# A change to a kernel

A Trainium2 kernel in raw Bass. Each change is traced through the code before it is run; then its result is given, and at the end why.

## The inputs

From the reference program:

~~~python
D_MODEL = 1024
BATCH = 1
SEQ = 512
DEPTH = 2
GRID_W = 64
CTX_LEN = 256
EPS = 1e-6
F_GROUPS = 4
F_GROUP_DIM = D_MODEL // 16
F_WIDTH = F_GROUPS * F_GROUP_DIM
M_HEADS = 4
M_HEAD_DIM = 3 * D_MODEL // 32
M_WIDTH = M_HEADS * M_HEAD_DIM
M_CHUNK = 64
K_CONV = 5
A_HEADS = 4
A_NOPE = 64
A_ROPE = 32
A_V = 3 * D_MODEL // 32
A_WIDTH = A_HEADS * A_V
Q_LORA = D_MODEL // 4
KV_LORA = D_MODEL // 8
Q_BLOCK = 128
ROPE_THETA = 10000.0
MLP_HIDDEN = 4 * D_MODEL
IN_WIDTHS = (F_WIDTH, M_WIDTH, M_WIDTH, M_WIDTH, M_WIDTH, 4 * M_HEADS, Q_LORA, KV_LORA, A_ROPE)
IN_WIDTH = F_WIDTH + 4 * M_WIDTH + 4 * M_HEADS + Q_LORA + KV_LORA + A_ROPE
MIX_WIDTH = F_WIDTH + M_WIDTH + A_WIDTH
HEAD_DIM = 64
A_Q_HEADS = 8
A_KV_HEADS = 2
B_GROUPS = ((128, 1), (512, 4), (2048, 16))
B_HEADS = 4
N_B = len(B_GROUPS)
D_FF = 4 * D_MODEL
A_Q_W = A_Q_HEADS * HEAD_DIM
A_KV_W = A_KV_HEADS * HEAD_DIM
B_W = B_HEADS * HEAD_DIM
IN_W = sum(IN_SIZES)
_drawn_inputs = setup_inputs
def setup_inputs(seed=0):
    out = dict(first_inputs(seed))
    for name, value in second_inputs(seed + 1).items():
        if name != "x":
            out[name + "_2"] = value
    return out
def setup_inputs(seed=0):
    import zlib
    import numpy as np
    out = dict(_drawn_inputs(seed))
    spreads = {}
    factors = {'g_norm1': 8.0,
     'g_norm2': 4.667,
     'g_mlstm': 8.0,
     'g_q_norm': 8.0,
     'g_kv_norm': 8.0,
     'g_final': 3.007,
     'g_mix_2': 4.308,
     'q_norm_a_2': 8.0,
     'k_norm_a_2': 8.0,
     'q_norm_b_2': 8.0,
     'k_norm_b_2': 8.0}
    for name, (base, spread) in spreads.items():
        noise = np.random.default_rng([zlib.crc32(name.encode()), seed]).standard_normal(out[name].shape)
        drawn = base * np.exp(spread * noise) if base else spread * noise
        out[name] = __import__('jax').numpy.asarray(drawn.astype(out[name].dtype))
    for name, factor in factors.items():
        out[name] = (out[name] * factor).astype(out[name].dtype)
    return out
~~~

## The kernel

This version passes the check below. Parts that the changes do not touch are left out, as marked.

~~~python
from contextlib import ExitStack, contextmanager
import concourse.bass as bass
from concourse import mybir
P = 128
D = 1024
KC = D // P
S = 512
C = 256
T_ALL = S + C
NT = S // P
NTC = T_ALL // P
EPS = 1e-6
MH, MD = 4, 96
NOPE, ROPE, AV = 64, 32, 96
# ... lines 15 to 17 left out
TILE = 2048
# ... lines 19 to 21 left out
PCOLS = 128
NEG = -1e30
PB, PG1, PG2, PGQ, PGKV, PBI, PBF, PCONV, PGM = 0, 48, 56, 64, 66, 67, 68, 69, 109
PQA, PKA, PQB = 64, 65, 66
# ... lines 26 to 31 stand in the diff
F32R = mybir.dt.float32r
ALU = mybir.AluOpType
ACT = mybir.ActivationFunctionType
AX = mybir.AxisListType
class Tally:
    def __init__(self, engine, name, per_pass):
        self.e, self.name, self.per_pass = engine, name, per_pass
        self.count, self.frames, self.tile, self.path = {}, [], 0, ()
    def _value(self, key):
        value = self.count.get(key, 0)
        for i, per in self.frames:
            if per.get(key):
                value = value + i * per[key]
        return value
    def next(self, key, k=1):
        self.count[key] = self.count.get(key, 0) + k
        return self._value(key)
    def now(self, key, more=0):
        return self._value(key) + more
    @contextmanager
    def loop(self, n, name):
        where = (self.name, *self.path, name)
        per = self.per_pass.get(where, {})
        start = dict(self.count)
        tile = self.tile
        with self.e.Fori(0, n) as i:
            self.frames.append((i, per))
            self.path = (*self.path, name)
            yield i
            self.path = self.path[:-1]
            self.frames.pop()
        assert (self.tile - tile) % 2 == 0, where
        step = {k: v - start.get(k, 0) for k, v in self.count.items() if v != start.get(k, 0)}
        assert per in ({}, step), where
        self.per_pass[where] = step
        for k, v in step.items():
            self.count[k] += (n - 1) * v
def segments(n):
    return [(0, S)] if n == S else [(0, S), (S, n)]
def program(nc, io, per_pass):
    with ExitStack() as ctx:
        def sb(name, shape, dt=F32):
            return ctx.enter_context(nc.sbuf_tensor(name, shape, dt))
        def sem(name):
            return ctx.enter_context(nc.semaphore(name))
# ... lines 77 to 83 left out
        raw = [sb(f"raw{i}", [P, TILE]) for i in range(2)]
        arena = sb("arena", [P, ARENA])
        ident = sb("ident", [P, P])
        ones = sb("ones", [P, P])
        prm = sb("prm", [P, PCOLS])
        cact = sb("cact", [P, 4, KC, 2])
        mod = sb("mod", [P, 48, 2])
        gain = sb("gain", [P, 2, KC, 2])
        gfin = sb("gfin", [P, KC])
        eps = sb("eps", [P, 1])
        small = sb("small", [P, 80])
        mxg = sb("mxg", [P, 32])
        pp = [ctx.enter_context(nc.psum_tensor(f"pair{i}", [P, PAIR_COLS], F32)) for i in range(4)]
# ... lines 97 to 100 left out
        def area(off, *shape, parts=P):
            n = 1
            for s in shape:
                n *= s
            assert off + n <= ARENA, (off, shape)
            v = arena[0:parts, off:off + n]
            if len(shape) == 2:
                v = v.rearrange("p (a b) -> p a b", b=shape[1])
            if len(shape) == 3:
                v = v.rearrange("p (a b c) -> p a b c", b=shape[1], c=shape[2])
            return v
        raw_in = [sem(f"raw_in{i}") for i in range(2)]
        w_hi_done = sem("w_hi_done")
        w_lo_done = sem("w_lo_done")
# ... lines 115 to 117 left out
        pair_free = [sem(f"pair_free{i}") for i in range(4)]
        phase = sem("phase_done")
        phase_seen = sem("phase_seen")
# ... lines 121 to 123 left out
        const_in = {n: sem(f"const_in_{n}") for n in ("start", "fourier", "mla", "gqa", "dilated", "prm")}
        mod_in = [sem(f"mod_in{i}") for i in range(MOD_FIRST)]
        mod_used = sem("mod_used")
        act_dve = sem("act_dve")
# ... lines 128 to 130 left out
        dve_pe = sem("dve_pe")
# ... lines 132 to 149 left out
        head_w = sem("head_weights_in")
        out_done = sem("out_done")
        x_in = sem("x_in")
        x_done = sem("x_chunk_final")
# ... lines 154 to 159 stand in the diff
        maxt_sb = sem("max_rows_in_sbuf")
        st_ready = sem("scores_t_ready")
        st_probs = sem("probs_t_in_sbuf")
        st_used = sem("probs_t_used")
        st_free = sem("outputs_read")
        dl_scores = sem("dilated_scores")
        dl_unit_free = sem("dilated_unit_free")
        dl_max = sem("dilated_maxima")
        dl_shift = sem("dilated_shift_ready")
        dl_masked = sem("dilated_scores_masked")
# ... lines 170 to 180 stand in the diff
        n_r = area(3 * T_ALL, T_ALL)
        n_t = [area((4 + i) * T_ALL, T_ALL) for i in range(2)]
        n_f = [area((6 + i) * T_ALL, T_ALL) for i in range(2)]
        m_r = [area((8 + i) * T_ALL, T_ALL) for i in range(2)]
# ... lines 185 to 191 left out
        g_negm = area(0, T_ALL, parts=36)
# ... lines 193 to 259 left out
        d_y = [x[:, 2 * i:2 * i + 2, S:T_ALL] for i in range(2)]
        d_sum, d_res = x[:, 4:6, S:T_ALL], x[:, 6:8, S:T_ALL]
        d_mx = [mxg[:, 8 * i:8 * i + 8].rearrange("p (a b) -> p a b", b=2) for i in range(3)]
        gate = [area(i * KC * S, KC, S) for i in range(2)]
# ... lines 264 to 269 stand in the diff
        c_ss = small[:, 56:62]
        c_rr = small[:, 62:68]
        def head_units(n_q, q, k, v, scale, dv, chunks_ctx, p, pt, y):
            out = []
            for i in range(n_q):
# ... lines 275 to 277 left out
                out.append(dict(
                    s=[(q[:, i * P:(i + 1) * P], k[:, a:b], a, b) for a, b in keys], lo=lo, hi=hi, scale=scale,
# ... lines 280 to 314 left out
        def dil_mask(n):
            at, k = ((0, 448), (448, 448), (896, P), (896 + P, P))[n]
# ... lines 317 to 334 left out
        def decay_parts(j, d, ctx_q):
            cols, diag = spans(j, d, ctx_q)
            out = []
            for lo, hi in cols:
                if diag is None or not lo <= diag < hi:
                    out.append((negm_b[d], lo, hi))
                    continue
# ... lines 342 to 344 left out
                if diag + P < hi:
                    out.append((negm_b[d], diag + P, hi))
            return out
        S_PAIR = (1, 0, 1, 0, 1, 0)
# ... lines 349 to 367 stand in the diff
            sp.dma_start(io["out"], x[:, :, 0:S]).then_inc(out_done, 16)
            sp.wait_ge(out_done, 16)
        @block.tensor
        def _(pe):
            t = Tally(pe, "pe", per_pass)
            pe.sem_inc(tile_used, 2)
            pe.sem_inc(mod_used, MOD_FIRST)
            pe.sem_inc(pv_done, 2)
            pe.sem_inc(st_used, 3)
            pe.sem_inc(dl_used, 3)
            def barrier():
                pe.drain().then_inc(phase, 1)
                pe.wait_ge(phase, t.next(phase, 4))
                pe.sem_inc(phase_seen, 1)
            def take_pair(p):
                pe.wait_ge(pair_free[p], t.next(pair_free[p]))
            def pair_read(p):
                pe.wait_ge(pair_free[p], t.now(pair_free[p], 1))
            def tile():
                slot = t.tile % 2
                t.tile += 1
                pe.wait_ge(w_lo_done, t.next("w_pe") + 2)
# ... lines 390 to 392 left out
            def feature_job(w, kc, rows, c0, m, width, rhs, n, p, signal, k_wait=None):
# ... lines 394 to 403 left out
            def plain_job(p, parts, signal):
                take_pair(p)
                for out, a, b, first, last in parts:
                    mm = pe.matmul(out, a, b, start=first, stop=last)
                mm.then_inc(signal, 1)
            U, H = (u_hi, u_lo), (h_hi, h_lo)
            def token_job(w, c0, m, width, toks, p, signal):
                take_pair(p)
                for at, tok in toks:
                    for k in range(KC):
                        for i, (a, b) in enumerate(passes(H, w)):
# ... lines 415 to 447 stand in the diff
                j = 0
                for _ in range(tiles):
                    w = tile()
# ... lines 451 to 453 left out
                    for c in range(per_tile):
                        feature_job(w, kc, rows, c * P, P, c_wide, U, n, j % 2,
                                    tile_used if c == per_tile - 1 else job_dve)
                        j += 1
            def mlp_group(n, layer, i, first_group):
# ... lines 459 to 463 left out
                for half in range(2):
                    w = tile()
                    for c in range(4):
                        first = (lambda k: pe.wait_ge(hid_lo, t.next(hid_lo) + 2)) if half == 0 and c == 0 else None
                        feature_job(w, 4, P, c * P, P, 512, U, n, c % 2, tile_used if c == 3 else job_dve, first)
# ... lines 469 to 475 stand in the diff
                    mlp_group(n, layer, i + 1, False)
                mlp_group(n, layer, HID // GRP - 1, False)
            def fourier(n):
                w = tile()
                for c in range(2):
                    feature_job(w, KC, P, c * P, P, 256, H, n, c, tile_used if c else job_act,
# ... lines 482 to 487 stand in the diff
                    tok = slice(i * P, (i + 1) * P)
                    plain_job(i % 2, [(pp[i % 2][:, c * 256:(c + 1) * 256], f_pf[:, c, tok], f_b, True, True)
                                      for c in range(2)], job_dve)
                pair_read(0)
                pair_read(1)
                for c in range(2):
                    cols = [slice(c * 256 + a * P, c * 256 + (a + 1) * P) for a in range(2)]
                    parts = [(pp[c][:, 0:S], f_v[:, i, cols[a]], f_c[:, a, i, :], i + a == 0, i == NT - 1 and a == 1)
                             for i in range(NT) for a in range(2)]
                    if n > S:
                        parts += [(pp[c][:, S:n], f_v[:, NT + i, cols[a]], f_cc[:, a, i, :], i + a == 0, i + a == 2)
                                  for i in range(2) for a in range(2)]
                    plain_job(c, parts, job_act)
                out_proj(2, P, n, 1, 8, 1024)
            def mlstm(n):
# ... lines 503 to 512 left out
                pe.wait_ge(dve_pe, t.next(dve_pe))
# ... lines 514 to 523 left out
                def turn_output():
                    pe.wait_ge(dve_pe, t.next(dve_pe))
# ... lines 526 to 530 left out
                for h in range(MH):
                    for d in range(2):
                        pe.wait_ge(dve_pe, t.next(dve_pe))
# ... lines 534 to 541 left out
                    pe.wait_ge(dve_pe, t.next(dve_pe, 2))
                    def scores(j):
                        p = S_PAIR[j]
                        key = slice(258 + j * P, 258 + (j + 1) * P) if j < NT else slice((j - NT) * P, (j - NT + 1) * P)
                        parts = [(pp[p][:, 0:S], co[1][:, key], co[0][:, 258:258 + S], True, True)]
# ... lines 547 to 550 left out
                    for j in range(NTC):
# ... lines 552 to 555 left out
                        for d in range(2):
                            pe.wait_ge(weighted, t.next(weighted))
                            for lo, hi in spans(j, d, ctx_q)[0]:
                                for at in range(lo, hi, P):
                                    i = at // P
                                    col = i * 97 if i < NT else S + (i - NT) * 97
                                    first = j == i == 0 or j == i == NT
# ... lines 563 to 568 left out
                pe.wait_ge(dve_pe, t.next(dve_pe))
                out_proj(MH, MD, n, 2, 4, 512)
            def attend(units):
                m = len(units)
                for k in steps(units):
# ... lines 574 to 588 left out
                    if 0 <= k - 3 < m:
                        u = units[k - 3]
                        pe.wait_ge(y_done, t.next(y_done))
                        if u["yt"]:
                            width, col = u["yt"]
# ... lines 594 to 604 left out
            def mla(n):
# ... lines 606 to 620 left out
                for h in range(MH):
# ... lines 622 to 629 left out
                    for i in range(NTC):
                        at = i * AV if i < 3 else S + (i - 3) * AV
# ... lines 632 to 727 left out
            def dilated():
# ... lines 729 to 736 left out
                def scores(n, b, by_key):
# ... lines 738 to 742 left out
                    first = True
                    for at, width, c, w in dil_blocks(n):
                        for fixed, window in ((hi[0], hi[1]), (lo[0], hi[1]), (hi[0], lo[1])):
                            for hh in range(2):
                                rows = slice(64 * hh, 64 * hh + 64)
# ... lines 748 to 750 left out
                            first = False
# ... lines 752 to 757 left out
                def turn(b):
                    pe.wait_ge(dl_max, t.next(dl_max))
                    take_unit(b)
                    for a in range(2):
                        for c in range(NT):
                            mm = pe.transpose(dil_unit(b)[0:2, a, c * P:(c + 1) * P], d_mx[a][:, c, :], ident[:])
                    mm.then_inc(dl_scores, 1)
                def by_key(n, b):
# ... lines 766 to 769 left out
                    parts = [(at, width, d_nat[:, w]) for at, width, _, w in dil_blocks(n)] if n < 2 else [(0, S, d_res)]
                    for at, width, shift in parts:
                        for hh in range(2):
                            rows = slice(64 * hh, 64 * hh + 2)
# ... lines 774 to 867 left out
                    for c in range(2):
                        feature_job(w, KC, P, c * P, P, 256, H, S, c, tile_used if c else job_dve)
            barrier()
            first_mod()
# ... lines 872 to 877 stand in the diff
                norm(n)
                mlp(n, layer)
            norm(S)
            for layer in range(2, 4):
                norm(S)
# ... lines 883 to 885 left out
                norm(S)
# ... lines 887 to 889 left out
        def _(act):
            t = Tally(act, "act", per_pass)
            for p in range(4):
                act.sem_inc(pair_free[p], 1)
            act.sem_inc(st_probs, 2)
            def barrier():
                act.drain().then_inc(phase, 1)
                act.wait_ge(phase, t.next(phase, 4))
                act.sem_inc(phase_seen, 1)
            def finish(ins, *signals):
                ins.then_inc(own_act, 1)
                act.wait_ge(own_act, t.next(own_act))
                for s in signals:
                    act.sem_inc(s, 1)
            def split():
                slot = t.tile % 2
                t.tile += 1
                act.wait_ge(raw_in[slot], t.next(raw_in[slot], 16))
                act.wait_ge(tile_used, t.next("split"))
                act.activation(w_hi[slot][:], raw[slot][:], ACT.Copy).then_inc(w_hi_done, 1)
            def job(last=False):
                if last:
                    act.wait_ge(tile_used, t.now("split", 1))
                else:
                    act.wait_ge(job_act, t.next(job_act))
            def rsqrt_mean(out, psum, width, p, to=act_dve):
                finish(act.activation(out, psum, ACT.Ln, bias=eps[0:out.shape[0], 0:1], scale=1.0 / width),
                       *([pair_free[p]] if p is not None else []))
# ... lines 918 to 936 stand in the diff
                act.activation(n_sq[j % 2][:, 0:n], x[:, j, 0:n], ACT.Square).then_inc(act_dve, 1)
            def norm(n, which=None, fresh=False, early=None):
                if fresh:
                    for j in range(KC):
                        square(j, n)
                barrier()
                if early:
                    early()
                job()
                if which is None:
                    rsqrt_mean(n_r[:, 0:n], pp[0][:, 0:n], D, 0)
                    return
                finish(act.activation(n_r[:, 0:n], pp[0][:, 0:n], ACT.Ln, bias=eps[:, 0:1], scale=1.0 / D), pair_free[0])
                finish(act.activation(n_r[:, 0:n], n_r[:, 0:n], ACT.Exp, scale=-0.5), act_dve, act_pool)
                for j in range(KC):
                    if j % 2:
                        act.wait_ge(dve_act, t.next(dve_act))
                    else:
                        act.wait_ge(t_even, t.next(t_even))
                    for s, (a, b) in enumerate(segments(n)):
                        ins = act.activation(h_hi[:, j, a:b], n_t[j % 2][:, a:b], ACT.Identity,
                                             bias=mod[:, 24 * which + j, s:s + 1], scale=gain[:, which, j, s:s + 1])
                    ins.then_inc(act_dve, 1)
            def mlp(n, layer):
# ... lines 961 to 982 left out
                if layer < 3:
                    act.dma_start(prm[:], io["prm"][layer + 1]).then_inc(const_in["prm"], 16)
# ... lines 985 to 990 left out
            def fourier_constants():
                act.dma_start(arena[:, 8 * T_ALL:8 * T_ALL + F_CONST], io["fconst"]).then_inc(const_in["fourier"], 16)
            def fourier(n):
                split()
                for c in range(2):
                    job(last=c == 1)
                    act.activation(f_pf[:, c, 0:n], pp[c][:, 0:n], ACT.Copy).then_inc(pair_free[c], 1)
                for c in range(2):
                    job()
                    act.activation(u_hi[:, c, 0:n], pp[c][:, 0:n], ACT.Copy).then_inc(act_dve, 1)
                split()
            def mlstm(n):
# ... lines 1003 to 1014 left out
                act.activation(ga, ga, ACT.Ln, bias=ones[0:36, 0:1]).then_inc(act_dve, 1)
                for v in range(2):
                    split()
                    for i in range(3):
# ... lines 1019 to 1021 left out
                        act.activation(va[:, 2 * i:2 * i + 2, 2 * v:2 * v + 2, 0:MD], src, ACT.Copy)\
                           .then_inc(pair_free[p], 1)
                job()
                act.activation(emc.rearrange("p a b -> p (a b)"), pp[1][:, 0:NTC * 36], ACT.Exp).then_inc(pair_free[1], 1)
# ... lines 1026 to 1032 left out
                def normalise():
                    act.wait_ge(dve_act, t.next(dve_act))
                    act.activation(hsq[:, 0:nt, :], hh0[:, 0:nt, :], ACT.Square).then_inc(act_dve, 1)
                    act.wait_ge(dve_act, t.next(dve_act))
                    rsqrt_mean(c_rr[:, 0:nt], c_ss[:, 0:nt], MD, None)
                def output(h):
                    act.wait_ge(dve_act, t.next(dve_act))
                    act.activation(u_hi[0:MD, h, 0:n], yf[:, 0:n], ACT.Copy).then_inc(act_dve, 1)
                project()
                for h in range(MH):
# ... lines 1043 to 1048 left out
                    for a in range(2):
                        act.wait_ge(dve_act, t.next(dve_act))
                        act.activation(ce[a][:, 0:770], co[a][:, 0:770], ACT.Sigmoid).then_inc(act_dve, 1)
# ... lines 1052 to 1134 left out
            def gqa():
# ... lines 1136 to 1162 left out
                act.activation(g_nm[64:72, :], bank(2)[0:8, :], ACT.Copy, scale=-1.0).then_inc(maxt_sb, 1)
                def sums(j):
                    act.wait_ge(st_used, t.now("st_base") + 4 * (j + 1) + 3)
                    act.activation(g_sum[0:64, :], bank(4 + 2 * (j % 2))[64:128, :], ACT.Copy)
                    act.activation(g_sum[64:128, :], bank(5 + 2 * (j % 2))[0:64, :], ACT.Copy).then_inc(act_dve, 1)
                def high(j):
                    act.wait_ge(dve_act, t.next(dve_act))
                    act.activation(u6_hi[:, j, :], g_y[j % 2], ACT.Copy).then_inc(act_dve, 1)
# ... lines 1171 to 1182 left out
            def dilated():
                barrier()
                act.dma_start(arena[:, 0:B0], io["brope"][1]).then_inc(const_in["dilated"], 16)
                act.dma_start(d_mask, io["mask"]).then_inc(const_in["dilated"], 16)
# ... lines 1187 to 1191 left out
                def values(g, i):
# ... lines 1193 to 1197 left out
                    ins.then_inc(pair_free[i], 1)
                def shifts():
                    act.wait_ge(dve_act, t.next(dve_act))
                    act.activation(d_nat[64:66, :], d_nat[0:2, :], ACT.Copy)
                    act.activation(d_res[64:66], d_res[0:2], ACT.Copy).then_inc(dl_shift, 1)
                def probs(pr, n, b):
# ... lines 1204 to 1206 left out
                    finish(act.activation(d_p[(4 * pr + n) % 3][:, :, 0:k], dil_unit(b)[:, :, 0:k], ACT.Exp,
                                          scale=64 ** -0.5),
                           dl_probs, *((pair_free[2], pair_free[3]) if b else (dl_unit_free,)))
                def sums():
                    act.wait_ge(dl_used, t.next(dl_used, 4) + 3)
                    act.activation(d_sum[0:64], halves(bank(6)[64:128, :]), ACT.Copy)
                    act.activation(d_sum[64:128], halves(bank(7)[0:64, :]), ACT.Copy).then_inc(act_dve, 1)
                def high(pr):
                    act.activation(halves(u6_hi[:, 4 + pr, :]), d_y[pr], ACT.Copy).then_inc(act_dve, 1)
# ... lines 1216 to 1248 left out
            def gates():
                barrier()
                for i in range(8):
                    split()
                    for c in range(2):
                        job(last=c == 1)
                        act.activation(gate[i // 4][:, 2 * (i % 4) + c, :], pp[c][:, 0:S], ACT.Sigmoid)\
                           .then_inc(pair_free[c], 1)
                exp_table()
                barrier()
                for i in range(4):
                    split()
                    for c in range(2):
                        act.wait_ge(dve_act, t.next(dve_act))
                        act.activation(h_hi[:, 2 * i + c, 0:S], mx_f[2 * c], ACT.Copy).then_inc(act_dve, 1)
                barrier()
                for i in range(4):
                    split()
# ... lines 1267 to 1282 stand in the diff
                norm(n, 1)
                mlp(n, layer)
            norm(S)
            for layer in range(2, 4):
                norm(S, 0, fresh=layer == 2)
# ... lines 1288 to 1290 left out
                norm(S, 1)
# ... lines 1292 to 1294 left out
        def _(dve):
            t = Tally(dve, "dve", per_pass)
            dve.sem_inc(w_lo_done, 2)
            dve.sem_inc(sq_free, 2)
            dve.sem_inc(decay_free, 2)
            dve.sem_inc(num_free, 1)
            dve.sem_inc(yt_free, 1)
            dve.sem_inc(rope_done, 2)
            dve.sem_inc(max_done, 2)
            dve.sem_inc(st_free, 2)
            dve.sem_inc(dl_unit_free, 1)
            dve.sem_inc(dl_out_free, 1)
            dve.sem_inc(mod_folded, MOD_RING)
            def barrier():
                dve.drain().then_inc(phase, 1)
                dve.wait_ge(phase, t.next(phase, 4))
                dve.sem_inc(phase_seen, 1)
            def finish(ins, *signals):
                ins.then_inc(own_dve, 1)
                dve.wait_ge(own_dve, t.next(own_dve))
                for s in signals:
                    dve.sem_inc(s, 1)
            def split():
                slot = t.tile % 2
# ... lines 1319 to 1321 left out
                dve.tensor_tensor(w_lo[slot][:], raw[slot][:], w_hi[slot][:].bitcast(F32), ALU.subtract)\
                   .then_inc(w_lo_done, 1)
            def job(last=False):
                if last:
                    dve.wait_ge(tile_used, t.now("split", 1))
                else:
                    dve.wait_ge(job_dve, t.next(job_dve))
            def heard(k=1):
                dve.wait_ge(act_dve, t.next(act_dve, k))
            def residual(j, n, p, which, squares=False):
# ... lines 1332 to 1334 left out
                if not squares:
                    ins.then_inc(pair_free[p], 1)
# ... lines 1337 to 1342 left out
            def add_square(j, n):
                heard()
                if j == 0:
                    ins = dve.tensor_copy(n_acc[:, 0:n], n_sq[0][:, 0:n])
                else:
                    ins = dve.tensor_tensor(n_acc[:, 0:n], n_acc[:, 0:n], n_sq[j % 2][:, 0:n], ALU.add)
                finish(ins, sq_free, *([dve_pe] if j == KC - 1 else []))
# ... lines 1350 to 1357 left out
            def fold(layer, s, w, sums, vectors, signal):
                dve.wait_ge(mod_in[s], t.next(mod_in[s], 16))
                dve.sem_inc(phase_seen, 1)
                for k in range(KC):
                    for v in range(vectors):
                        out, c = sums[:, v, :], cact[:, layer, k, v:v + 1]
                        if k == 0:
                            ins = dve.tensor_scalar(out, w[:, k, :], c, None, ALU.mult)
                        else:
                            ins = dve.scalar_tensor_tensor(out, w[:, k, :], c, out, ALU.mult, ALU.add)
# ... lines 1368 to 1397 stand in the diff
                    for j in range(KC):
                        finish(dve.scalar_tensor_tensor(x[:, j, 0:n], x[:, j, 0:n], gfin[:, j:j + 1], n_r[:, 0:n],
                                                        ALU.mult, ALU.mult), x_done)
                    return
                def scaled(j):
                    finish(dve.tensor_tensor(n_t[j % 2][:, 0:n], x[:, j, 0:n], n_r[:, 0:n], ALU.mult), dve_act)
                scaled(1)
                for j in range(KC):
                    if j % 2 == 0:
                        dve.wait_ge(t_even, t.next(t_even))
                        if j:
                            scaled(j + 1)
                    for s, (a, b) in enumerate(segments(n)):
                        ins = dve.tensor_scalar(n_f[j % 2][:, a:b], n_t[j % 2][:, a:b], gain[:, which, j, s:s + 1],
                                                mod[:, 24 * which + j, s:s + 1], ALU.mult, ALU.add)
                    finish(ins)
                    heard()
                    dve.tensor_tensor(h_lo[:, j, 0:n], n_f[j % 2][:, 0:n], H32[:, j, 0:n], ALU.subtract)\
                       .then_inc(h_ready, 1)
            def mlp(n, layer):
                def ring_fold(s):
                    if layer < 3:
                        dve.wait_ge(mod_used, t.next(mod_used) + MOD_FIRST - MOD_RING)
# ... lines 1421 to 1434 left out
                            job(last=c == 3)
                            residual(4 * half + c, n, c % 2, 1, last and layer < 3)
                group(False)
                with t.loop(HID // GRP - 2, f"mlp{layer}"):
# ... lines 1439 to 1447 stand in the diff
                for c in range(2):
                    heard()
                    dve.tensor_tensor(u_lo[:, c, 0:n], pp[c][:, 0:n], U32[:, c, 0:n], ALU.subtract)\
                       .then_inc(pair_free[c], 1)
                out_proj(n, 1, 8)
            def mlstm(n):
# ... lines 1454 to 1478 left out
                ins.then_inc(dve_pe, 1)
                split()
                job()
                dve.tensor_copy(ac.rearrange("p a b -> p (a b)"), pp[0][:, 0:NTC * 36]).then_inc(pair_free[0], 1)
# ... lines 1483 to 1487 left out
                def normalise(h):
# ... lines 1489 to 1510 left out
                    dve.tensor_tensor(hh0[:, 0:nt, :], hh0[:, 0:nt, :],
                                      c_rr[:, 0:nt].unsqueeze(2).to_broadcast([P, nt, MD]), ALU.mult).then_inc(dve_pe, 1)
# ... lines 1513 to 1520 left out
                for h in range(MH):
                    for d in range(2):
                        row = 32 * d + h
                        dve.tensor_scalar(nms[d], g_negm, ident[0:36, row:row + 1], None, ALU.mult).then_inc(dve_pe, 1)
# ... lines 1525 to 1559 left out
                    dve.wait_ge(pv_done, t.now(pv_done, 2))
# ... lines 1561 to 1580 left out
                        dve.tensor_scalar(nbc[:, c:c + 1], mxc[:, c:c + 1], -u["scale"], None, ALU.mult)\
# ... lines 1582 to 1739 left out
            def gates():
# ... lines 1741 to 1744 left out
                for i in range(4):
                    split()
                    for c in range(2):
# ... lines 1748 to 1750 left out
                        dve.tensor_tensor(a, pp[c][:, 0:S], gate[0][:, j, :], ALU.mult)
                        finish(dve.tensor_tensor(b, pp[c][:, S:2 * S], gate[1][:, j, :], ALU.mult), pair_free[c])
                        finish(dve.tensor_tensor(a, a, b, ALU.add), dve_act)
                        heard()
                        dve.tensor_tensor(h_lo[:, j, 0:S], a, H32[:, j, 0:S], ALU.subtract)
                barrier()
                for i in range(4):
                    split()
                    for c in range(2):
# ... lines 1760 to 1772 stand in the diff
                norm(n, 1)
                mlp(n, layer)
            norm(S)
            for layer in range(2, 4):
                norm(S, 0, fresh=layer == 2)
# ... lines 1778 to 1780 left out
                norm(S, 1)
# ... lines 1782 to 1784 left out
        def _(pool):
            t = Tally(pool, "pool", per_pass)
            pool.sem_inc(hid_full, 2)
            pool.sem_inc(hid_lo, 2)
            def barrier():
                pool.drain().then_inc(phase, 1)
                pool.wait_ge(phase, t.next(phase, 4))
                pool.sem_inc(phase_seen, 1)
            def norm(n):
                barrier()
                pool.wait_ge(act_pool, t.next(act_pool))
                for j in range(0, KC, 2):
                    if j:
                        pool.wait_ge(h_ready, t.next(h_ready, 2) - 1)
                    pool.tensor_tensor(n_t[0][:, 0:n], x[:, j, 0:n], n_r[:, 0:n], ALU.mult).then_inc(t_even, 1)
                t.next(h_ready, 2)
# ... lines 1801 to 1835 left out
            def rope_cos(count, qg, qc):
                for i in range(count):
                    pool.wait_ge(act_pool, t.next(act_pool))
                    pool.wait_ge(rope_done, t.next(rope_done))
                    pool.tensor_tensor(qc[i % 2], qg[i % 2], b_cos, ALU.mult).then_inc(pool_dve, 1)
# ... lines 1841 to 1851 left out
            for layer in range(2, 4):
# ... lines 1853 to 1855 left out
                pool.wait_ge(const_in["gqa"], t.next("gqa", 16))
                rope_cos(5, g_qg, g_qc)
                barrier()
                pool.wait_ge(const_in["dilated"], t.next("dilated", 32))
# ... lines 1860 to 1881 left out
def _weights(a):
    import numpy as np
    tiles = []
# ... lines 1885 to 1947 left out
def _constants():
# ... lines 1949 to 1960 left out
    parts = []
# ... lines 1962 to 1967 left out
    row, col = np.arange(S) // 64, np.arange(S) % 64
# ... lines 1969 to 1998 left out
def _pack(a):
# ... lines 2000 to 2008 left out
    prm = np.zeros((4, P, PCOLS), f4)
    cv = np.zeros((4, P, KC, 2), f4)
    modw = np.zeros((4 * MODT, P, KC * 256), f4)
    headw = np.zeros((2 * MH, P, HEADW), f4)
    for l in range(4):
        first = l < 2
# ... lines 2015 to 2038 left out
        else:
            prm[l, :, PQA] = np.tile(a["q_norm_a_2"][i], 2)
            prm[l, :, PKA] = np.tile(a["k_norm_a_2"][i], 2)
            for g in range(3):
                prm[l, :, PQB + 2 * g] = np.tile(a["q_norm_b_2"][i, g], 2)
                prm[l, :, PQB + 2 * g + 1] = np.tile(a["k_norm_b_2"][i, g], 2)
    out.update(prm=prm, cv=np.ascontiguousarray(cv.transpose(1, 0, 2, 3).reshape(P, -1)), modw=modw, headw=headw)
    return out
_OUT = (P, KC, S)
def build(nc, arrays, per_pass):
    io = {k: nc.dram_tensor(f"in_{k}_dram", v.shape, F32, kind="ExternalInput").ap() for k, v in arrays.items()}
    io["out"] = nc.dram_tensor("out_dram", _OUT, F32, kind="ExternalOutput").ap()
# ... lines 2051 to 2063 left out
~~~

## The check

Each version is built for the chip and then run in the instruction-level simulator with its race detector on. The run must end, and the outputs must be finite and agree with the reference within bounds. A version can fail by a data race, a semaphore race, a deadlock, NaN or inf, wrong values, a read of memory that it has not written, or a refusal by the build. The simulator fills memory that was never written with NaN and refuses most reads of bytes that still belong to an earlier tile.

## Change 1, to the kernel above

~~~diff
--- before.py
+++ after.py
@@ -26,6 +26,7 @@
 MODT = 24
 MASK_COLS = 2 * 448 + 2 * P
 MOD_FIRST, MOD_RING = 6, 3
+MOD_EARLY, MOD_NORM, MOD_FOLD = 14, 4, 6
 ARENA = 15360
 N_PHASES = 1 + 2 * 5 + 1 + 2 * 6 + 1
 F32 = mybir.dt.float32
@@ -154,6 +155,10 @@
         h_ready = sem("h_chunk_ready")
         t_even = sem("x_scaled_even")
         mod_folded = sem("mod_folded")
+        fold_done = sem("first_fold_done")
+        fold_used = sem("first_fold_used")
+        rows_in = sem("mod_rows_in_sbuf")
+        rows_turned = sem("mod_rows_turned")
         max_scores = sem("max_scores_ready")
         max_done = sem("max_reduced")
         maxt = sem("max_transposed")
@@ -170,11 +175,11 @@
         dl_probs = sem("dilated_probs_in_sbuf")
         dl_used = sem("dilated_probs_used")
         dl_out_free = sem("dilated_outputs_read")
-        mod_first = [area(i * KC * 256, KC, 256) for i in range(MOD_FIRST)]
+        mod_first = [area(3 * T_ALL + i * KC * 256, KC, 256) for i in range(5)]
         mod_ring = [area(12 * T_ALL + i * KC * 256, KC, 256) for i in range(MOD_RING)]
-        cvec = area(MOD_FIRST * KC * 256, 4, KC, 2)
-        cexp = area(MOD_FIRST * KC * 256 + 4 * KC * 2, 4, KC, 2)
-        fold_first = [area(MOD_FIRST * KC * 256 + 8 * KC * 2 + i * S, 2, 256) for i in range(MOD_FIRST // 2)]
+        M0 = 3 * T_ALL + 5 * KC * 256
+        rows_first, rows_last = area(M0, 1024, parts=2), area(M0 + 1024, 512, parts=2)
+        fold_first = [area(M0 + 1024 + i * S, 2, 256) for i in range(2)]
         fold_ring = [area(4 * T_ALL + i * S, 2, 256) for i in range(MOD_RING)]
         n_sq = [area(i * T_ALL, T_ALL) for i in range(2)]
         n_acc = area(2 * T_ALL, T_ALL)
@@ -264,6 +269,7 @@
         mx_f = [area(2 * KC * S + i * S, S) for i in range(4)]
         mxc, nbc, rsc, rrc = (small[:, i * 8:(i + 1) * 8] for i in range(4))
         g_mx = mxg[:].rearrange("p (a b) -> p a b", b=8)
+        cvec = small[:, 0:64].rearrange("p (a b c) -> p a b c", b=KC, c=2)
         c_den = small[:, 32:38]
         c_mx = small[:, 38:44]
         c_rd = [small[:, 44:50], small[:, 50:56]]
@@ -349,19 +355,30 @@
         @block.sync
         def _(sp):
             t = Tally(sp, "sp", per_pass)
-            sp.dma_start(x[:].rearrange("p a b -> p (a b)"), io["xt"]).then_inc(x_in, 16)
-            with t.loop(MODT // MOD_FIRST, "mod") as i:
-                for s in range(MOD_FIRST):
-                    used = t.next(mod_used)
-                    if s % 2 == 0:
-                        sp.wait_ge(mod_used, used)
-                        sp.dma_start(mod_first[s].rearrange("p a b -> p (a b)"), io["modw"][i * MOD_FIRST + s])\
-                          .then_inc(mod_in[s], 16)
+            def mod_tile(ti, slot):
+                sp.dma_start(mod_first[slot].rearrange("p a b -> p (a b)"), io["modw"][ti]).then_inc(mod_in[slot], 16)
+            for ti in range(MOD_EARLY):
+                if ti == 3:
+                    sp.dma_start(x[:].rearrange("p a b -> p (a b)"), io["xt"]).then_inc(x_in, 16)
+                if ti >= 3:
+                    sp.wait_ge(mod_used, MOD_FIRST + ti - 2)
+                mod_tile(ti, ti % 3)
             n_tiles = io["wt"].shape[0]
-            with t.loop(n_tiles // 2, "tiles") as i:
+            for slot in range(2):
+                sp.wait_ge(w_lo_done, t.next(w_lo_done))
+                sp.dma_start(raw[slot][:], io["wt"][slot]).then_inc(raw_in[slot], 16)
+            sp.wait_ge(mod_used, MOD_FIRST + 12)
+            mod_tile(14, 2)
+            sp.wait_ge(fold_done, MOD_FOLD - 1)
+            mod_tile(15, 3)
+            sp.wait_ge(fold_done, MOD_FOLD)
+            mod_tile(16, 4)
+            sp.wait_ge(mod_used, MOD_FIRST + 15)
+            mod_tile(17, 2)
+            with t.loop(n_tiles // 2 - 1, "tiles") as i:
                 for slot in range(2):
                     sp.wait_ge(w_lo_done, t.next(w_lo_done))
-                    sp.dma_start(raw[slot][:], io["wt"][i * 2 + slot]).then_inc(raw_in[slot], 16)
+                    sp.dma_start(raw[slot][:], io["wt"][i * 2 + (2 + slot)]).then_inc(raw_in[slot], 16)
             for slot in range(2):
                 sp.wait_ge(raw_in[slot], 16 * (n_tiles // 2))
             sp.wait_ge(phase, N_PHASES * 4)
@@ -415,33 +432,53 @@
                             mm = pe.matmul(pp[p][:, at:at + m], a[:, k, tok], b[:, k * width + c0:k * width + c0 + m],
                                            start=(k == 0 and i == 0), stop=(k == KC - 1 and i == 2))
                 mm.then_inc(signal, 1)
-            def mod_column(tiles, i, at):
-                return pp[3][:, bass.ds(i * (4 * tiles) + (S + at), 2)]
             def folded_products(tiles, i, s, sums, vectors):
                 for c in range(2):
                     for v in range(vectors):
                         out = pp[3][:, bass.ds(i * (4 * tiles) + (S + s * 4 + c * 2 + v), 3 - vectors)]
                         mm = pe.matmul(out, sums[:, v, c * P:(c + 1) * P], ones[:, 0:3 - vectors], start=True, stop=True)
-                mm.then_inc(mod_used, 1)
+                return mm
             def first_mod():
                 pe.wait_ge(dve_pe, t.next(dve_pe))
-                pe.sem_inc(phase_seen, 1)
-                with t.loop(MODT // MOD_FIRST, "mod") as i:
-                    for s in range(MOD_FIRST):
-                        if s % 2:
-                            pe.wait_ge(dve_pe, t.next(dve_pe))
-                            folded_products(MOD_FIRST, i, s, fold_first[s // 2], 2)
-                            continue
-                        pe.wait_ge(mod_in[s], t.next(mod_in[s], 16))
-                        for c in range(2):
-                            for k in range(KC):
-                                mm = pe.matmul(mod_column(MOD_FIRST, i, s * 4 + c * 2), mod_first[s][:, k, c * P:(c + 1) * P],
-                                               cact[:, 0, k, :], start=(k == 0), stop=(k == KC - 1))
-                        mm.then_inc(mod_used, 1)
+                rows = (pp[0], pp[1], pp[0], pp[2])
+                def folded(f):
+                    pe.wait_ge(fold_done, f + 1)
+                    for c in range(2):
+                        for v in range(2):
+                            at = S + (MODT - MOD_FOLD + f) * 4 + c * 2 + v
+                            mm = pe.matmul(pp[3][:, at:at + 1], fold_first[f % 2][:, v, c * P:(c + 1) * P], ones[:, 0:1],
+                                           start=True, stop=True)
+                    mm.then_inc(fold_used, 1)
+                for ti in range(MOD_EARLY):
+                    if ti % 4 == 0:
+                        take_pair((0, 1, 0, 2)[ti // 4])
+                    mod_row(ti, ti % 3, rows[ti // 4][0:2, ti % 4 * 256:(ti % 4 + 1) * 256])
+                    if ti in (5, 9):
+                        turn(ti // 4 - 1, rows_first, 8)
+                    if ti in (3, 5, 7, 9, 11, 13):
+                        folded((ti - 3) // 2)
+                turn(2, rows_first, 8)
+            def mod_row(ti, slot, out):
+                pe.wait_ge(mod_in[slot], t.next(mod_in[slot], 16))
+                for k in range(KC):
+                    mm = pe.matmul(out, cact[:, 0, k, :], mod_first[slot][:, k, :], start=(k == 0), stop=(k == KC - 1))
+                mm.then_inc(mod_used, 1)
+            def turn(g, rows, blocks):
+                pe.wait_ge(rows_in, t.next(rows_in))
+                for c in range(blocks):
+                    at = S + 16 * g + 2 * c
+                    mm = pe.transpose(pp[3][:, at:at + 2], rows[:, c * P:(c + 1) * P], ident[0:2, 0:2])
+                mm.then_inc(rows_turned, 1)
             def norm(n):
                 barrier()
                 pe.wait_ge(dve_pe, t.next(dve_pe))
                 plain_job(0, [(pp[0][:, a:b], ones[:], n_acc[:, a:b], True, True) for a, b in segments(n)], job_act)
+            def norm_mod():
+                take_pair(3)
+                for ti in range(14, 18):
+                    out = pp[2][0:2, ti % 4 * 256:(ti % 4 + 1) * 256] if ti < 16 else \
+                        pp[3][0:2, (ti - 16) * 256:(ti - 15) * 256]
+                    mod_row(ti, (2, 3, 4, 2)[ti - 14], out)
             def h_wait(k):
                 pe.wait_ge(h_ready, t.next(h_ready))
             def out_proj(kc, rows, n, tiles, per_tile, c_wide):
@@ -469,7 +506,7 @@
                 if layer < 3:
                     for s in range(MOD_RING):
                         pe.wait_ge(mod_folded, t.next(mod_folded) + MOD_RING)
-                        folded_products(MOD_RING, i, s, fold_ring[s], 2 if layer == 0 else 1)
+                        folded_products(MOD_RING, i, s, fold_ring[s], 2 if layer == 0 else 1).then_inc(mod_used, 1)
             def mlp(n, layer):
                 mlp_group(n, layer, 0, True)
                 with t.loop(HID // GRP - 2, f"mlp{layer}") as i:
@@ -482,6 +519,9 @@
                                 None if c else h_wait)
                 pair_read(0)
                 pair_read(1)
+                if n > S:
+                    turn(3, rows_first, 8)
+                    turn(4, rows_last, 4)
                 pe.wait_ge(const_in["fourier"], t.next("fourier", 16))
                 nt = n // P
                 for i in range(nt):
@@ -872,6 +912,8 @@
             for layer in range(2):
                 n = T_ALL if layer == 0 else S
                 norm(T_ALL)
+                if layer == 0:
+                    norm_mod()
                 fourier(n)
                 mlstm(n)
                 mla(n)
@@ -918,19 +960,44 @@
                 act.activation(out, out, ACT.Exp, scale=-0.5).then_inc(to, 1)
             def exp_table():
                 act.preload_act_table_set("natural_log_exp_and_others")
-            def load_mod(layer, slots, i, s):
-                act.dma_start(slots[s].rearrange("p a b -> p (a b)"),
-                              io["modw"][i * len(slots) + (layer * MODT + s)]).then_inc(mod_in[s], 16)
+            def load_mod(layer, slots, i, s, slot=None):
+                slot = s if slot is None else slot
+                act.dma_start(slots[slot].rearrange("p a b -> p (a b)"),
+                              io["modw"][i * len(slots) + (layer * MODT + s)]).then_inc(mod_in[slot], 16)
             def first_mod():
                 act.dma_start(prm[:], io["prm"][0]).then_inc(const_in["prm"], 16)
                 act.wait_ge(const_in["start"], 48)
-                act.activation(cexp, cvec, ACT.Exp, scale=-1.0).then_inc(act_dve, 1)
-                with t.loop(MODT // MOD_FIRST, "mod") as i:
-                    for s in range(MOD_FIRST):
-                        used = t.next(mod_used)
-                        if s % 2:
-                            act.wait_ge(mod_used, used)
-                            load_mod(0, mod_first, i, s)
+                for f in range(2):
+                    load_mod(0, mod_first, 0, 18 + f, 3 + f)
+                act.activation(cact[:], cvec, ACT.Exp, scale=-1.0).then_inc(act_dve, 1)
+                def more(f):
+                    act.wait_ge(fold_done, f - 1)
+                    load_mod(0, mod_first, 0, 18 + f, 3 + f % 2)
+                def rows(g, p):
+                    act.wait_ge(mod_used, MOD_FIRST + 4 * (g + 1))
+                    act.wait_ge(rows_turned, g)
+                    finish(act.activation(rows_first, pp[p][0:2, :], ACT.Copy), pair_free[p], rows_in)
+                more(2)
+                square(0, T_ALL)
+                square(1, T_ALL)
+                rows(0, 0)
+                more(3)
+                square(2, T_ALL)
+                square(3, T_ALL)
+                rows(1, 1)
+                square(4, T_ALL)
+                square(5, T_ALL)
+                more(4)
+                square(6, T_ALL)
+                square(7, T_ALL)
+                more(5)
+                rows(2, 0)
+            def late_rows():
+                act.wait_ge(mod_used, MOD_FIRST + 18)
+                fourier_constants()
+                act.wait_ge(rows_turned, 3)
+                finish(act.activation(rows_first, pp[2][0:2, :], ACT.Copy), pair_free[2], rows_in)
+                finish(act.activation(rows_last, pp[3][0:2, 0:S], ACT.Copy), pair_free[3], rows_in)
             def square(j, n):
                 act.wait_ge(x_done, t.next(x_done))
                 act.wait_ge(sq_free, t.next(sq_free))
@@ -1267,16 +1334,17 @@
                     square(2 * i, S)
                     square(2 * i + 1, S)
             exp_table()
+            act.dma_start(small[:, 0:64], io["cv"]).then_inc(const_in["start"], 16)
             act.dma_start(ident[:], io["ident"]).then_inc(const_in["start"], 16)
             act.dma_start(gfin[:], io["gfin"]).then_inc(const_in["start"], 16)
-            act.dma_start(cvec.rearrange("p a b c -> p (a b c)"), io["cv"]).then_inc(const_in["start"], 16)
-            act.wait_ge(x_in, 16)
             barrier()
             first_mod()
             split()
             for layer in range(2):
                 n = T_ALL if layer == 0 else S
-                norm(T_ALL, 0, fresh=layer == 0, early=fourier_constants)
+                norm(T_ALL, 0, early=fourier_constants if layer else None)
+                if layer == 0:
+                    late_rows()
                 fourier(n)
                 mlstm(n)
                 mla(n, layer)
@@ -1368,30 +1436,47 @@
                     finish(ins, *([signal] if k == KC - 1 else []))
             def first_mod():
                 heard()
-                finish(dve.tensor_scalar(cexp, cexp, 1.0, None, ALU.add))
-                finish(dve.reciprocal(cexp, cexp))
-                finish(dve.tensor_tensor(cact[:], cvec, cexp, ALU.mult), dve_pe)
-                with t.loop(MODT // MOD_FIRST, "mod"):
-                    for s in range(1, MOD_FIRST, 2):
-                        fold(0, s, mod_first[s], fold_first[s // 2], 2, dve_pe)
-                for s in range(0, MOD_FIRST, 2):
-                    t.next(mod_in[s], 16 * (MODT // MOD_FIRST))
-                set_mod(MODT)
-            def set_mod(tiles):
+                finish(dve.tensor_scalar(cact[:], cact[:], 1.0, None, ALU.add))
+                finish(dve.reciprocal(cact[:], cact[:]))
+                finish(dve.tensor_tensor(cact[:], cact[:], cvec, ALU.mult), dve_pe)
+                def first_fold(f):
+                    if f >= 2:
+                        dve.wait_ge(fold_used, f - 1)
+                    fold(0, 3 + f % 2, mod_first[3 + f % 2], fold_first[f % 2], 2, fold_done)
+                first_fold(0)
+                dve.wait_ge(x_in, 16)
+                dve.sem_inc(x_done, KC)
+                first_fold(1)
+                for j in range(4):
+                    add_square(j, T_ALL)
+                first_fold(2)
+                first_fold(3)
+                for j in range(4, KC):
+                    add_square(j, T_ALL)
+                first_fold(4)
+                first_fold(5)
+                for s, k in ((0, 5), (1, 5), (2, 6)):
+                    t.next(mod_in[s], 16 * k)
+                t.next(mod_used, MOD_EARLY + MOD_NORM)
                 dve.wait_ge(const_in["prm"], t.next("prm", 16))
-                dve.wait_ge(mod_used, t.next(mod_used, tiles) + MOD_FIRST)
-                finish(dve.tensor_tensor(mod[:], pp[3][:, S:S + 96].rearrange("p (a b) -> p a b", b=2),
-                                         prm[:, PB:PB + 48].unsqueeze(2).to_broadcast([P, 48, 2]), ALU.add))
-                for which, col in ((0, PG1), (1, PG2)):
-                    dve.scalar_tensor_tensor(gain[:, which], mod[:, 24 * which + 8:24 * which + 16, :], 1.0,
-                                             prm[:, col:col + 8].unsqueeze(2).to_broadcast([P, 8, 2]), ALU.add, ALU.mult)
+                dve.wait_ge(rows_turned, 3)
+                set_half(0, PG1)
+            def set_half(which, col):
+                at = 24 * which
+                finish(dve.tensor_tensor(mod[:, at:at + 24, :],
+                                         pp[3][:, S + 48 * which:S + 48 * which + 48].rearrange("p (a b) -> p a b", b=2),
+                                         prm[:, PB + at:PB + at + 24].unsqueeze(2).to_broadcast([P, 24, 2]), ALU.add))
+                dve.scalar_tensor_tensor(gain[:, which], mod[:, at + 8:at + 16, :], 1.0,
+                                         prm[:, col:col + 8].unsqueeze(2).to_broadcast([P, 8, 2]), ALU.add, ALU.mult)
+            def set_mod():
+                dve.wait_ge(const_in["prm"], t.next("prm", 16))
+                dve.wait_ge(mod_used, t.now(mod_used) + MOD_FIRST)
+                set_half(0, PG1)
+                set_half(1, PG2)
             def norm(n, which=None, fresh=False):
                 if fresh:
                     for j in range(KC):
-                        if which == 0 and t.count.get("first", 0) == 0:
-                            dve.sem_inc(x_done, 1)
                         add_square(j, n)
-                    t.count["first"] = 1
                 barrier()
                 heard()
                 if which is None:
@@ -1439,9 +1524,13 @@
                     group(False)
                 group(True)
                 if layer < 3:
-                    set_mod(0)
+                    set_mod()
             def fourier(n):
                 split()
+                if n > S:
+                    dve.wait_ge(rows_turned, 5)
+                    dve.wait_ge(fold_used, MOD_FOLD)
+                    set_half(1, PG2)
                 for i in range(n // P):
                     job()
                     dve.tensor_copy(f_v[:, i, :], pp[i % 2][:, 0:512]).then_inc(pair_free[i % 2], 1)
@@ -1760,13 +1849,12 @@
                         job(last=c == 1)
                         residual(2 * i + c, S, c, 0, squares=True)
             dve.wait_ge(const_in["start"], 48)
-            dve.wait_ge(x_in, 16)
             barrier()
             first_mod()
             split()
             for layer in range(2):
                 n = T_ALL if layer == 0 else S
-                norm(T_ALL, 0, fresh=layer == 0)
+                norm(T_ALL, 0)
                 fourier(n)
                 mlstm(n)
                 mla(n)
~~~

### Trace

1. Hunks in order.
 - Constants MOD_EARLY 14, MOD_NORM 4, MOD_FOLD 6.
 - Four new semaphores: `fold_done`, `fold_used`, `rows_in`, `rows_turned`.
 - Arena: `mod_first` becomes 5 slots from 3*T_ALL; `rows_first`, `rows_last` and a two-slot `fold_first` follow; `cvec` moves into `small`.
 - sync: early tiles 0..13 over slots 0..2, x after tile 2, two weight tiles, then mod tiles 14..17 in slots 2, 3, 4, 2; the weight loop loses one trip.
 - tensor: row-form products into pp[0], pp[1], pp[0], pp[2]; transposes into pp[3] from column S; `norm_mod`; two turns in `fourier`.
 - scalar: loads of tiles 18..23 into slots 3 and 4, squares moved into `first_mod`, `rows`, `late_rows`.
 - vector: six folds, `set_half`, tally corrections; the `x_in` wait moves.

2. Arena, with T_ALL = 768. `mod_first` slots start at 2304, 4352, 6400, 8448 and 10496, ending at 12544 = M0. `rows_first` is 12544..13568, `fold_first[0]` 13568..14080, `fold_first[1]` 14080..14592; the limit is 15360. `rows_last` shares 13568..14080 with `fold_first[0]`. Is a fold still being read when `late_rows` writes it? `act.wait_ge(mod_used, MOD_FIRST + 18)` needs row 17 on PE, which comes after all six `folded(f)` on the in-order matmul stream. That overlap closes.

3. Norm scratch against slots still in use: n_r is 2304..3072, n_t 3072..4608, n_f 4608..6144. They lie in slots 0 and 1, last read by rows 12 and 13, which precede the norm matmul signalled to ACT. Slot 2 starts at 6400, beyond n_f, so tiles 14 and 17 do not meet the norm. The squares (0..1536) and n_acc (1536..2304) lie below 2304. `fourier_constants` writes from 6144 only after `mod_used` 24, when every row is consumed. The places of f_pf and f_v are left out, so their distance from `rows_first` cannot be settled.

4. Is the start constant complete? Three DMAs give 48; DVE waits 48 before the barrier and ACT before the Exp. `cact` is written by ACT, reworked in place by DVE with `finish`, then signalled on `dve_pe`. `cvec` uses 64 of `small`'s 80 columns. Legal and ordered.

5. Could the first phase deadlock? PE row 3 then waits `fold_done` 1, which DVE gives from tile 18 alone. Row 5 calls turn(0): ACT `rows(0, 0)` waits mod_used 6+4 = 10, met by row 3. `rows(1, 1)` needs 14 (row 7) and rows_turned 1; both come before PE's turn(1) after row 9. `rows(2, 0)` needs 18 (row 11) and rows_turned 2. DVE fold 2 needs fold_used 1 (after row 3), fold 3 needs 2 (row 5), fold 4 needs 3 (row 7), fold 5 needs 4 (row 9). ACT `more(4)` needs fold_done 3, and squares 0..3, which DVE adds before fold 2, are issued earlier. sync reuses slot ti%3 at mod_used 6+ti-2, that is after row ti-3. No cycle appears.

6. PSUM. Rows 12 and 13 fill pp[2][0:2, 0:512] after take_pair(2), rows 14 and 15 the remaining 512 columns; rows 16 and 17 use pp[3][0:2, 0:512]. pp[3] columns S onward are another bank, where DVE's `set_half(0)` reads after rows_turned 3. Does any PE write to that bank meet this read? The next is turn(3), in `fourier`, beyond the norm barrier that DVE passes after the read. `set_half(1)` reads after rows_turned 5 and fold_used 6. Each 256-column group ends before the next starts in its bank, so the `has_written` clearing by a first matmul, which the Trainium skill describes per bank and quadrant, harms no open group.

7. Slot semaphores, as totals. Slots 0 and 1 receive 5 tiles each (0,3,6,9,12 and 1,4,7,10,13); slot 2 gets 2,5,8,11,14,17, which is 6. DVE's `((0, 5), (1, 5), (2, 6))` matches for the ring that follows. Slot 3 receives 18, 20, 22 from ACT and then 15 from sync; slot 4 receives 19, 21, 23 and then 16. mod_in[3] therefore reads 16, 32, 48, and 64 only when tile 15 has landed.

8. What target does PE use for tiles 15 and 16? `mod_row` has `pe.wait_ge(mod_in[slot], t.next(mod_in[slot], 16))`. `t` is PE's own Tally; `next` adds 16 to its own count, from 0. PE calls it on slots 0..2 during the early rows. The folds on slots 3 and 4 are waited for by DVE, in DVE's Tally. `first_mod`, `mod_row` and `norm_mod` are printed whole, and none advances PE's count for mod_in[3] or mod_in[4] before rows 15 and 16. So row 14 waits mod_in[2] >= 80 (correct), row 15 waits mod_in[3] >= 16, row 16 waits mod_in[4] >= 16, row 17 waits mod_in[2] >= 96 (correct).

9. Does another line order row 15 after the DMA of tile 15? Tile 18 already satisfies the wait, since folded(0) on PE followed it. sync issues tile 15 after fold_done 5, but PE's waits are on folds, `phase`, `dve_pe` and `pair_free`; none follows the completion of the slot 3 DMA. Row 14's wait covers a DMA issued earlier on the sync queue, and the wait for tile 17 comes only at row 17, after rows 15 and 16. The Trainium skill's DMA page says two DMAs on one queue are not ordered in completion and that only the full semaphore increment shows data has landed. So the write of `mod_first[3]` and PE's read are unordered, and the same holds for `mod_first[4]` with tile 16.

10. Is it a semaphore fault instead? Increments of mod_in[3] come from two queues, but tile 15's issue follows fold_done 5, which follows DVE's wait at 48. The increments are sequential; the threshold is merely too low. The hazard is on the bytes.

11. Remaining places. Weight loop: two tiles ahead, then n_tiles//2 - 1 trips indexed i*2+2+slot, tallies continuing from 1; consistent. `t.next(mod_used, 18)` on DVE agrees with 6+18 as the new total. x is awaited by DVE before it signals `x_done`, and the other readers come after a barrier.

12. Weighing: slots, banks and counts hold except PE's thresholds for slots 3 and 4. In practice the tiles may land in time, giving right numbers, but no wait orders those reads on any schedule, so the race detector should report the SBUF access between the sync DMA and the matmul at the first norm. The forecast is a data race.

Verdict before the run: it fails with a data race (chance of passing: 7 in 100).

### Result

The version failed with a data race.

~~~text
RaceCondition: Single-core race (core 0)
READ(arena) without proper synchronization with prior op WRITE(arena) that updates mod_in3 to 64, but this READ only waited on mod_in3 >= 48. The prior op is SDMA packets on HWDGE queue of SP (qSPDynamicHW) engines 0,1,2,3,4,5,6,7,8,9,10,11,12,13,14,15 (#18 on engine 0).
Prior Instruction I-85 :  SP DMACopy wait:S[first_fold_done]>=5 out=[dt.float32@arena_set+8448:[[15360, 128], [1, 2048]]] in=[dt.float32@in_modw_dram_set+3932160:[[2048, 128], [1, 2048]]] queue=qSPDynamicHW mode=Copy oob_is_err=True cce_op=AluOpType.bypass single_packet=False ant_dge_precooked=True  update:S[mod_in3]+=16
Current Instruction I-338 :  PE Matmult wait:S[mod_in3]>=16 out=[dt.float32@pair2_set+768:[[1024, 2], [1, 256]]] in=[dt.float32@arena_set+8448:[[15360, 128], [1, 256]], dt.float32@cact_set:[[64, 128], [1, 2]]] start_tensor_calc=True stop_tensor_calc=False tile_size=(128, 32) tile_position=(0, 0) 
~~~

## Trying a fix

Steps 8 and 9 found this fault. I-85 is the SP copy of tile 15 to arena+8448, taking mod_in3 to 64; I-338 is row 15's Matmult, waiting only 16. PE must first count the three fold loads, 48, on both mod_in[3] and mod_in[4].

~~~diff
--- before.py
+++ after.py
@@ -476,4 +476,6 @@
             def norm_mod():
                 take_pair(3)
+                for slot in (3, 4):
+                    t.next(mod_in[slot], 48)
                 for ti in range(14, 18):
                     out = pp[2][0:2, ti % 4 * 256:(ti % 4 + 1) * 256] if ti < 16 else \
~~~

Rows 15 and 16 now wait for 64, the total that tiles 15 and 16 bring, and both copies are issued without needing those rows, so no deadlock appears. Slots 0 to 2 keep their counts, and norm_mod runs once, outside any loop. The remaining risk is a second fault behind this one: the left-out places of f_pf and f_v against rows_first, or a left-out ACT count in the ring. The printed counts balance, so passing is likely. Chance of passing: 82 in 100.

The patched version passed the check.

The run confirms that with both waits at 64 the reads of tiles 15 and 16 are ordered, and that the values agree; the patched version was not run on a chip. It cures the fault and gives up nothing of the change: each wait names the load that its row needs. That the slot 4 half is needed follows from the code, since no run tested it alone. The forecast's worry over `f_pf`, `f_v` and a ring count guessed at left-out lines. Its "outside any loop" holds only for `t.loop`: `norm_mod()` stands in the Python `for layer in range(2)`, and `if layer == 0` makes it run once.

## Why change 1 failed

The rule is in the code: `t.next(mod_in[slot], 16)` returns the calling engine's own running count, while the semaphore counts every load. Before the change each slot of the first phase had one consumer, PE on the even ones and DVE on the odd ones, so count and total agreed.

A run of the failing version on a chip could give wrong values: the Trainium skill's DMA page says that only the full increment shows that the data has landed.

The trace in hindsight. Steps 7 to 9 decided it.

Step 9 has one false count: "PE's waits are on folds, `phase`, `dve_pe` and `pair_free`" leaves out `rows_in`, for which `turn` waits three times before `norm_mod`, and the waits on `mod_in`, which the same step treats separately. The `rows_in` waits follow ACT's copies of rows, not tile 15's completion, so the finding stands. In step 11 "tallies continuing from 1" is also off: the two early weight tiles leave sync's count of `w_lo_done` at 2, so the loop's first wait is for 3; the order it found is still consistent.

Step 3 left the places of `f_pf` and `f_v` open because their lines are left out; the run of the patched version raised no objection there.

To carry over. When a buffer slot passes from one consuming engine to another and each engine keeps its own semaphore tally, add up all earlier increments on that slot. Unless another wait already orders the new load before the read, the new consumer's first wait must reach that total plus the increment of the load that it needs.
